# A change to a kernel

A Trainium2 kernel in Tile. Each change is traced through the code before it is run; then its result is given, and at the end why.

## The reference

~~~python
import jax, jax.numpy as jnp
from jax import lax
import numpy as np
D_MODEL = 2048
BATCH = 1
SEQ = 512
DEPTH = 1
D_RWKV = D_MODEL // 2
D_POOL = D_MODEL - D_RWKV
HEAD_SIZE = 64
N_HEADS = D_RWKV // HEAD_SIZE
DECAY_LORA = 64
ICLR_LORA = 64
VRES_LORA = 32
POOL_WINDOWS = (2, 4, 8, 16)
N_POOL_GROUPS = len(POOL_WINDOWS)
POOL_GROUP_DIM = D_POOL // N_POOL_GROUPS
D_PLE = 256
N_SHIFT = 3 * D_RWKV + DECAY_LORA + ICLR_LORA
N_IN = N_SHIFT + D_RWKV + 2 * D_POOL
RMS_EPS = 1e-6
GN_EPS = 64e-5
KK_EPS = 1e-12
kernel_name = "hybrid_rwkv7_multiscale_pool_trunk"
def rms_norm(x, g):
    xf = x.astype(jnp.float32)
    y = xf * lax.rsqrt(jnp.mean(xf * xf, axis=-1, keepdims=True) + RMS_EPS)
    return (y * g.astype(jnp.float32)).astype(x.dtype)
def token_shift(s):
    return jnp.pad(s, ((0, 0), (1, 0), (0, 0)))[:, :-1]
def wkv7_scan(r, w, k, v, kk, a):
    B, T, H, N = r.shape
    def step(S, inp):
        r_t, w_t, k_t, v_t, kk_t, a_t = inp
        sa = jnp.einsum('bhvk,bhk->bhv', S, -kk_t)
        S = (S * w_t[:, :, None, :]
             + sa[..., None] * (kk_t * a_t)[:, :, None, :]
             + v_t[..., None] * k_t[:, :, None, :])
        y_t = jnp.einsum('bhvk,bhk->bhv', S, r_t)
        return S, y_t
    xs = tuple(jnp.moveaxis(t, 1, 0) for t in (r, w, k, v, kk, a))
    S0 = jnp.zeros((B, H, N, N), jnp.float32)
    _, ys = lax.scan(step, S0, xs)
    return jnp.moveaxis(ys, 0, 1)
def head_group_norm(y, w, b):
    B, T, H, N = y.shape
    mean = jnp.mean(y, axis=-1, keepdims=True)
    var = jnp.mean(jnp.square(y - mean), axis=-1, keepdims=True)
    yn = (y - mean) * lax.rsqrt(var + GN_EPS)
    return yn.reshape(B, T, H * N) * w.astype(jnp.float32) + b.astype(jnp.float32)
def causal_multiscale_pool(u):
    B, T, _ = u.shape
    ug = u.astype(jnp.float32).reshape(B, T, N_POOL_GROUPS, POOL_GROUP_DIM)
    c = jnp.cumsum(ug, axis=1)
    pos = jnp.arange(1, T + 1, dtype=jnp.float32)
    means = []
    for g, win in enumerate(POOL_WINDOWS):
        cg = c[:, :, g]
        prev = jnp.pad(cg, ((0, 0), (win, 0), (0, 0)))[:, :T]
        cnt = jnp.minimum(pos, jnp.float32(win))
        means.append((cg - prev) / cnt[None, :, None])
    mean = jnp.stack(means, axis=2)
    return mean - ug
def setup_inputs(seed: int = 0) -> dict:
    key = jax.random.key(seed)
    ks = jax.random.split(key, 24)
    f32 = jnp.float32
    nrm = lambda k, s, sc: jax.random.normal(k, s, f32) * sc
    L = DEPTH
    return {
        "x": nrm(ks[0], (BATCH, SEQ, D_MODEL), 1.0),
        "p": nrm(ks[1], (DEPTH, BATCH, SEQ, D_PLE), 1.0),
        "norm_g": 1.0 + nrm(ks[2], (L, D_MODEL), 0.02),
        "w_in": nrm(ks[3], (L, D_MODEL, N_IN), D_MODEL ** -0.5),
        "mu": jax.random.uniform(ks[4], (L, N_SHIFT), f32),
        "w0": jax.random.uniform(ks[5], (L, D_RWKV), f32, minval=-6.0, maxval=1.0),
        "w_up": nrm(ks[6], (L, DECAY_LORA, D_RWKV), 0.1 * DECAY_LORA ** -0.5),
        "a0": nrm(ks[7], (L, D_RWKV), 0.1),
        "a_up": nrm(ks[8], (L, ICLR_LORA, D_RWKV), 0.1 * ICLR_LORA ** -0.5),
        "v0": nrm(ks[9], (L - 1, D_RWKV), 0.1),
        "v_down": nrm(ks[10], (L - 1, D_RWKV, VRES_LORA), D_RWKV ** -0.5),
        "v_up": nrm(ks[11], (L - 1, VRES_LORA, D_RWKV), 0.5 * VRES_LORA ** -0.5),
        "k_k": 0.85 + nrm(ks[12], (L, D_RWKV), 0.02),
        "k_a": 1.0 + nrm(ks[13], (L, D_RWKV), 0.02),
        "r_k": nrm(ks[14], (L, N_HEADS, HEAD_SIZE), 0.1),
        "ln_w": 1.0 + nrm(ks[15], (L, D_RWKV), 0.02),
        "ln_b": nrm(ks[16], (L, D_RWKV), 0.01),
        "w_pool": nrm(ks[17], (L, N_POOL_GROUPS, POOL_GROUP_DIM, POOL_GROUP_DIM), POOL_GROUP_DIM ** -0.5),
        "pool_scale": 0.5 + nrm(ks[18], (L, D_POOL), 0.05),
        "w_out": nrm(ks[19], (L, D_MODEL, D_MODEL), D_MODEL ** -0.5),
        "w_ple": nrm(ks[20], (L, D_PLE, D_MODEL), D_PLE ** -0.5),
        "w_pg": nrm(ks[21], (L, D_MODEL, D_MODEL), D_MODEL ** -0.5),
        "b_pg": nrm(ks[22], (L, D_MODEL), 0.01),
        "final_g": 1.0 + nrm(ks[23], (D_MODEL,), 0.02),
    }
def reference(x, p, norm_g, w_in, mu, w0, w_up, a0, a_up, v0, v_down, v_up, k_k, k_a, r_k,
              ln_w, ln_b, w_pool, pool_scale, w_out, w_ple, w_pg, b_pg, final_g):
    B, T, _ = x.shape
    dt = x.dtype
    f32 = jnp.float32
    v_first = None
    o1 = D_RWKV
    o2 = 2 * D_RWKV
    o3 = 3 * D_RWKV
    o4 = o3 + DECAY_LORA
    for i in range(DEPTH):
        h = rms_norm(x, norm_g[i])
        z = jnp.einsum('btd,dn->btn', h, w_in[i])
        zs = z[..., :N_SHIFT]
        g_rwkv = z[..., N_SHIFT:N_SHIFT + D_RWKV]
        u = z[..., N_SHIFT + D_RWKV:N_SHIFT + D_RWKV + D_POOL]
        g_pool = z[..., N_SHIFT + D_RWKV + D_POOL:]
        zs = zs + (token_shift(zs) - zs) * mu[i]
        r = zs[..., :o1]
        k = zs[..., o1:o2]
        v = zs[..., o2:o3]
        wd = zs[..., o3:o4]
        ad = zs[..., o4:]
        w_loglog = -jax.nn.softplus(-(w0[i] + jnp.tanh(wd) @ w_up[i])) - 0.5
        decay = jnp.exp(-jnp.exp(w_loglog.astype(f32)))
        a = jax.nn.sigmoid(a0[i] + ad @ a_up[i])
        if i == 0:
            v_first = v
        else:
            nu = jax.nn.sigmoid(v0[i - 1] + (v @ v_down[i - 1]) @ v_up[i - 1])
            v = v + (v_first - v) * nu
        kk = (k * k_k[i]).astype(f32).reshape(B, T, N_HEADS, HEAD_SIZE)
        kk = kk / jnp.maximum(jnp.linalg.norm(kk, axis=-1, keepdims=True), KK_EPS)
        k = k * (1.0 + (a - 1.0) * k_a[i])
        rh = r.astype(f32).reshape(B, T, N_HEADS, HEAD_SIZE)
        kh = k.astype(f32).reshape(B, T, N_HEADS, HEAD_SIZE)
        vh = v.astype(f32).reshape(B, T, N_HEADS, HEAD_SIZE)
        ah = a.astype(f32).reshape(B, T, N_HEADS, HEAD_SIZE)
        wh = decay.reshape(B, T, N_HEADS, HEAD_SIZE)
        y = wkv7_scan(rh, wh, kh, vh, kk, ah)
        y = head_group_norm(y, ln_w[i], ln_b[i])
        bonus = jnp.sum(rh * kh * r_k[i].astype(f32), axis=-1, keepdims=True) * vh
        y_rwkv = (y + bonus.reshape(B, T, D_RWKV)).astype(dt) * jax.nn.silu(g_rwkv)
        d = causal_multiscale_pool(u).astype(dt)
        y_pool = jnp.einsum('btgc,gcd->btgd', d, w_pool[i]).reshape(B, T, D_POOL)
        y_pool = y_pool * pool_scale[i] * jax.nn.silu(g_pool)
        y_mix = jnp.concatenate([y_rwkv, y_pool], axis=-1)
        x = x + jnp.einsum('btc,cd->btd', y_mix, w_out[i])
        gate = jax.nn.sigmoid(jnp.einsum('btd,de->bte', x, w_pg[i]) + b_pg[i])
        x = x + gate * jnp.einsum('btq,qd->btd', p[i], w_ple[i])
    return rms_norm(x, final_g)
_drawn_inputs = setup_inputs
def setup_inputs(seed=0):
    import zlib
    import numpy as np
    out = dict(_drawn_inputs(seed))
    spreads = {}
    factors = {'norm_g': 3.573,
     'w_up': 52.104,
     'a0': 3.607,
     'a_up': 3.809,
     'k_k': 200.0,
     'k_a': 7.509,
     'ln_w': 64.0,
     'ln_b': 200.0,
     'pool_scale': 21.985,
     'b_pg': 200.0,
     'final_g': 23.773,
     'p': 8.0,
     'w_ple': 8.0,
     'w_pg': 8.0}
    for name, (base, spread) in spreads.items():
        noise = np.random.default_rng([zlib.crc32(name.encode()), seed]).standard_normal(out[name].shape)
        drawn = base * np.exp(spread * noise) if base else spread * noise
        out[name] = __import__('jax').numpy.asarray(drawn.astype(out[name].dtype))
    for name, factor in factors.items():
        out[name] = (out[name] * factor).astype(out[name].dtype)
    return out
~~~

## The kernel

This version passes the check below. Parts that the changes do not touch are left out, as marked.

~~~python
import math
from contextlib import ExitStack
import concourse.bass as bass
import concourse.tile as tile
from concourse import mybir
from concourse.masks import make_identity
from concourse._compat import with_exitstack
F32 = mybir.dt.float32
F32R = mybir.dt.float32r
I32 = mybir.dt.int32
AF = mybir.ActivationFunctionType
ALU = mybir.AluOpType
P = 128
T = 512
D = 2048
KT = D // P
NT = T // P
DR = 1024
NJ = DR // P
LORA = 64
C = 64
NCH = T // C
DPLE = 256
WINDOWS = (2, 4, 8, 16)
O_R, O_K, O_V, O_L, O_G = 0, DR, 2 * DR, 3 * DR, 3 * DR + 128
O_U, O_GP = O_G + DR, O_G + 2 * DR
KAPPA = math.exp(-0.5)
CK = 4
@with_exitstack
def trunk_kernel(ctx: ExitStack, tc: tile.TileContext, x, p, norm_g, w_in, mu, w0, w_up, a0, a_up,
                 k_k, k_a, r_k, ln_w, ln_b, w_pool, pool_scale, w_out, w_ple, w_pg, b_pg, final_g, out):
    nc = tc.nc
    PSUM = bass.MemoryType.PSUM
    x, p, w_in, w_out, w_ple, w_pg = x[0], p[0, 0], w_in[0], w_out[0], w_ple[0], w_pg[0]
    out = out[0]
    cst = ctx.enter_context(tc.tile_pool(name="cst", bufs=1))
    dram = ctx.enter_context(tc.tile_pool(name="dram", bufs=2, space=bass.MemoryType.DRAM))
    wp = ctx.enter_context(tc.tile_pool(name="wp", bufs=4))
    hp = ctx.enter_context(tc.tile_pool(name="hp", bufs=1))
    s2 = ctx.enter_context(ExitStack())
    psA = s2.enter_context(tc.tile_pool(name="psA", bufs=2, space=PSUM))
    psM = s2.enter_context(tc.tile_pool(name="psM", bufs=3, space=PSUM))
    sx = ctx.enter_context(ExitStack())
    xp = sx.enter_context(tc.tile_pool(name="xp", bufs=4))
    psX = sx.enter_context(tc.tile_pool(name="psX", bufs=3, space=PSUM))
    xs = []
    def load_x(tt, parts):
        xt = xp.tile([P, D], F32, name=f"xt{tt}", tag="xt")
        w_ = D // parts
        for i in range(parts):
            nc.sync.dma_start(out=xt[:, i * w_:(i + 1) * w_], in_=x[tt * P:(tt + 1) * P, i * w_:(i + 1) * w_])
        xs.append(xt)
    load_x(0, 4)
    ngr = xp.tile([KT, P], F32, name="ngr", bufs=1)
    nc.sync.dma_start(out=ngr, in_=norm_g[0].rearrange("(r c) -> r c", c=P))
    load_x(1, 4)
    epsr = cst.tile([P, 1], F32, name="epsr")
    nc.gpsimd.memset(epsr, 1e-6)
    warm = cst.tile([P, 1], F32, name="warm")
    nc.scalar.activation(warm, epsr, AF.Sqrt)
    ident = cst.tile([P, P], F32, name="ident")
    make_identity(nc, ident)
    def keep_if(ap, pattern, cmp, base, mult, fill=0.0):
        nc.gpsimd.affine_select(out=ap, in_=ap, pattern=pattern, compare_op=cmp, fill=fill,
                                base=base, channel_multiplier=mult)
    blkf = xp.tile([P, P], F32, name="blkf", bufs=1)
# ... lines 67 to 69 left out
    blk = cst.tile([P, P], F32R, name="blk")
    nc.vector.tensor_copy(blk, blkf)
    seg = cst.tile([P, T], F32, name="seg")
    nc.gpsimd.memset(seg, 1.0)
    nc.gpsimd.memset(seg.rearrange("p (c t) -> p c t", t=C)[:, :, 0:1], 0.0)
    msk = cst.tile([P, 3, C], F32, name="msk")
# ... lines 76 to 80 left out
    i32 = cst.tile([P, 8, 32], F32, name="i32")
# ... lines 82 to 89 left out
    for n_, _, r_ in names:
        col[n_] = nr
        nr += r_
    prow = xp.tile([nr, P], F32, name="prow", bufs=1)
    prm = cst.tile([P, nr], F32, name="prm")
    ngc = cst.tile([P, KT], F32, name="ngc")
    dprm = cst.tile([P, 25 + 9 * 8], F32, name="dprm")
    def pc(n_, i):
        return prm[:, col[n_] + i:col[n_] + i + 1]
    def dp(o, i):
        return dprm[:, o + i:o + i + 1]
    hhi = hp.tile([P, KT, T], F32R, name="hhi", tag="ahi")
    hlo = hp.tile([P, KT, T], F32R, name="hlo", tag="alo")
    def wsplit(src, kt, n, nm):
        raw = wp.tile([P, kt, n], F32, name=f"raw_{nm}", tag="raw")
        nc.sync.dma_start(out=raw, in_=src)
        hi = wp.tile([P, kt, n], F32R, name=f"whi_{nm}", tag="whi")
        lo = wp.tile([P, kt, n], F32R, name=f"wlo_{nm}", tag="wlo")
        nc.scalar.copy(hi, raw)
        nc.vector.tensor_tensor(lo, raw, hi.bitcast(F32), ALU.subtract)
        return hi, lo
    def split(hi, lo, src):
        c_ = nc.scalar.copy(hi, src)
        nc.vector.tensor_tensor(lo, src, hi.bitcast(F32), ALU.subtract)
        return c_
    def rsqrt(y, v, t):
        nc.vector.tensor_scalar(y.bitcast(I32), v.bitcast(I32), -0.5, float(0x5F3759DF), ALU.mult, ALU.add)
        nc.vector.tensor_scalar(v, v, -0.5, None, ALU.mult)
        for _ in range(3):
            if v.shape[-1] * v.shape[1] == 1:
                nc.vector.scalar_tensor_tensor(t, y, v, y, ALU.mult, ALU.mult)
            else:
                nc.vector.tensor_tensor(t, y, v, ALU.mult)
                nc.vector.tensor_tensor(t, t, y, ALU.mult)
            nc.vector.scalar_tensor_tensor(y, t, 1.5, y, ALU.add, ALU.mult)
    pin = [False]
    def mm(*a, **k):
        i = nc.tensor.matmul(*a, **k)
        return tc.keep_in_program_order(i) if pin[0] else i
    def tr(*a):
        i = nc.tensor.transpose(*a)
        return tc.keep_in_program_order(i) if pin[0] else i
    def mm3(ps, wh, wl, xh, xl, first, last):
        mm(ps, wh, xh, start=first, stop=False)
        mm(ps, wh, xl, start=False, stop=False)
        return mm(ps, wl, xh, start=False, stop=last)
    plan, ready = [], {}
    def plan_cols(c0, nm):
        for c in range(KT // CK):
            plan.append((nm, c, w_in[c * CK * P:(c + 1) * CK * P, c0:c0 + P].rearrange("(k p) n -> p k n", p=P), CK, P))
    def chunk(nm, c, ahead=2):
        while (nm, c) not in ready or ahead > 0:
            if (nm, c) in ready:
                ahead -= 1
            if not plan:
                break
            n_, c_, src, kt, w_ = plan.pop(0)
            if (n_, c_) not in ready:
                ready[n_, c_] = wsplit(src, kt, w_, f"{n_}_{c_}")
        return ready.pop((nm, c))
    yd = dram.tile([KT, P, T], F32, name="yd", bufs=1)
    LORD = (2, "l", "l", "l", "l", 3)
# ... lines 152 to 154 left out
    EC = 512
# ... lines 156 to 164 left out
    pled = dram.tile([T, D], F32, name="pled", bufs=1)
# ... lines 166 to 185 left out
    def load_l():
        n_, c_, src, kt, w_ = plan.pop(0)
        raw = wp.tile([P, kt, w_], F32, name=f"raw_{n_}_{c_}", tag="raw")
        nc.sync.dma_start(out=raw, in_=src)
        lraw.append(raw)
# ... lines 191 to 195 left out
    for n_, src, r_ in names:
        flat = src[0].rearrange("h n -> (h n)") if n_ == "r_k" else src[0]
        nc.sync.dma_start(out=prow[col[n_]:col[n_] + r_, :], in_=flat.rearrange("(r c) -> r c", c=P))
    WPOS, SPOS = (5, 7, 9, 11), (5, 10)
    def stats(tt, parts=2):
        w_ = D // parts
        ss = xp.tile([P, parts], F32, name=f"ss{tt}", tag="ss")
        for i in range(parts):
            cs = slice(i * w_, (i + 1) * w_)
            junk = xp.tile([P, w_], F32, name=f"junk{tt}_{i}", tag=f"junk{i % 2}", bufs=2)
# ... lines 206 to 210 left out
        rs = xp.tile([P, 1], F32, name=f"rs{tt}", tag="rs")
# ... lines 212 to 221 left out
    pt = psM.tile([P, T], F32, name="pt_prm", tag="m")
# ... lines 223 to 225 left out
    zl = psA.tile([P, T], F32, name="zl", tag="acc")
    def half(hf):
        return slice(256 * hf, 256 * hf + 256)
    def xt_half(hf, d):
        hc = half(hf)
        pt = (psM, psX)[d % 2].tile([P, T], F32, name=f"pt_h{hf}_{d}", tag="mx"[d % 2])
        for i in range(2):
            src = xs[2 * hf + i][:, d * P:(d + 1) * P]
            nc.tensor.transpose(pt[:, i * P:(i + 1) * P], src, ident)
        nc.scalar.activation(hhi[:, d, hc], pt[:, 0:256], AF.Copy, scale=ngc[:, d:d + 1])
        nc.vector.scalar_tensor_tensor(hlo[:, d, hc], pt[:, 0:256], ngc[:, d:d + 1], hhi[:, d, hc].bitcast(F32),
                                       ALU.mult, ALU.subtract)
    def z_half(hf, d):
        hc = half(hf)
        wh, wl = wl_[d // CK]
        mm3(zl[:, hc], wh[:, d % CK, :], wl[:, d % CK, :], hhi[:, d, hc], hlo[:, d, hc], d == 0, d == KT - 1)
    wl_ = []
    for d in range(KT):
        xt_half(0, d)
        if d in WPOS:
            c = len(wl_)
            wh = wp.tile([P, CK, P], F32R, name=f"whi_l_{c}", tag="whi")
            wl = wp.tile([P, CK, P], F32R, name=f"wlo_l_{c}", tag="wlo")
# ... lines 249 to 257 left out
    pt = psM.tile([P, T], F32, name="pt_prm", tag="m")
# ... lines 259 to 262 left out
    for g, win in enumerate(WINDOWS):
        t_ = cst.tile([P, win], F32, name=f"rc{g}")
# ... lines 265 to 267 left out
    def derived(o, n_, cnt, m_, a_):
        nc.vector.tensor_scalar(dprm[:, o:o + cnt], prm[:, col[n_]:col[n_] + cnt], m_, a_, ALU.mult, ALU.add)
# ... lines 270 to 280 left out
    pp = spp.enter_context(tc.tile_pool(name="pp", bufs=2))
    s2a = ctx.enter_context(ExitStack())
    rw = s2a.enter_context(tc.tile_pool(name="rw", bufs=1))
    psS = s2a.enter_context(tc.tile_pool(name="psS", bufs=1, space=PSUM))
    psY = s2a.enter_context(tc.tile_pool(name="psY", bufs=2, space=PSUM))
    pin[0] = True
    wab = {}
    def load_ab(j):
        jc = slice(j * P, (j + 1) * P)
        w2 = []
        for nm, src in (("u", w_up), ("a", a_up)):
            raw = rw.tile([P, P], F32, name=f"{nm}r{j}", tag=f"l{nm}r")
            for h in range(2):
                nc.scalar.dma_start(out=raw[64 * h:64 * h + 64, :], in_=src[0, :, jc])
            w2.append((raw, rw.tile([P, P], F32R, name=f"{nm}s{j}", tag=f"l{nm}s")))
        wab[j] = w2
    load_ab(0)
    sbd = [rw.tile([P, P], F32, name=f"sbd{i}") for i in range(2)]
    zsp = [rw.tile([P, P], F32, name=f"zs{i}") for i in range(2)]
    uaz = [rw.tile([P, P], F32R, name=f"uaz{i}") for i in range(2)]
# ... lines 301 to 304 left out
    def shifted(ps, dst, mi):
        nc.scalar.activation(dst, ps, AF.Copy, scale=dp(0, mi))
        nc.vector.scalar_tensor_tensor(dst[:, 1:T], ps[:, 0:T - 1], pc("mu", mi), dst[:, 1:T], ALU.mult, ALU.add)
    def silu2(ps, dst):
        nc.scalar.activation(dst, ps, AF.Tanh, scale=0.5)
        nc.vector.scalar_tensor_tensor(dst, dst, 1.0, ps, ALU.add, ALU.mult)
    la = rw.tile([P, T], F32, name="la", tag="t", bufs=4)
    shifted(zl, la, 24)
    nc.scalar.activation(la[0:64, :], la[0:64, :], AF.Tanh)
    lal = rw.tile([P, T], F32R, name="lal")
    hh = []
    for nm, rows in (("u", slice(0, 64)), ("a", slice(64, 128))):
        dup = rw.tile([P, T], F32, name=f"dup_{nm}", tag="t", bufs=4)
        for h in range(2):
            nc.scalar.dma_start(out=dup[64 * h:64 * h + 64, :], in_=la[rows, :])
        t_ = rw.tile([P, T], F32R, name=f"{nm}hh")
# ... lines 321 to 326 left out
    def zcols(ps, nm):
        for c in range(KT // CK):
            wh, wl = chunk(nm, c)
            for k in range(CK):
                kk = c * CK + k
                mm3(ps, wh[:, k, :], wl[:, k, :], hhi[:, kk, :], hlo[:, kk, :], kk == 0, kk == KT - 1)
                place[0] = 3 * (kk + 1)
                yield 3
    def pool_unit(n):
        g, i = n // 4, n % 2
        win = WINDOWS[g]
        ps = psA.tile([P, T], F32, name=f"zb{n}", tag="acc")
        yield from zcols(ps, f"b{n}")
        if n % 4 < 2:
            u_ = pp.tile([P, T], F32, name=f"u{n}", tag="u")
# ... lines 342 to 344 left out
            while w_ < win:
                n_ = pp.tile([P, T], F32, name=f"sw{n}_{w_}", tag="sw")
# ... lines 347 to 351 left out
            if i == 0:
                dhl[g] = (pp.tile([P, 2, T], F32R, name=f"dh{g}", tag="dh", bufs=1),
                          pp.tile([P, 2, T], F32R, name=f"dl{g}", tag="dl", bufs=1))
# ... lines 355 to 358 left out
        sgp = pp.tile([P, T], F32, name=f"sgp{n}", tag="sgp", bufs=1)
        silu2(ps, sgp)
        pq = psM.tile([P, T], F32, name=f"pp{n}", tag="m")
# ... lines 362 to 369 left out
    def embed_unit(ec):
        ws = [chunk(f"e{ec}_{k}", 0) for k in range(2)]
        for tt in range(NT):
            ts_ = slice(tt * P, (tt + 1) * P)
            pq = (psA, psM)[tt % 2].tile([P, EC], F32, name=f"pple{ec}_{tt}", tag=("acc", "m")[tt % 2])
# ... lines 375 to 382 left out
            t_ = pp.tile([P, EC], F32, name=f"ple{ec}_{tt}", tag=("u", "sw")[tt % 2])
# ... lines 384 to 386 left out
    def stream():
        for kind, nm, j in jobs:
# ... lines 389 to 394 left out
            if kind == "p":
                for k in range(2):
                    pt = psM.tile([P, T], F32, name=f"ppt{k}", tag="m")
                    for tt in range(NT):
                        tr(pt[:, tt * P:(tt + 1) * P], pn[0][:, tt, k * P:(k + 1) * P], ident)
                    a_ = rw.tile([P, T], F32R, name=f"phi{k}", tag=("sk", "sr")[k], bufs=2)
                    b_ = rw.tile([P, T], F32R, name=f"plo{k}", tag=("sv", "sg")[k], bufs=2)
# ... lines 402 to 405 left out
            ps = psA.tile([P, T], F32, name=f"z{nm}{j}", tag="acc")
            yield from zcols(ps, f"{nm}{j}")
            t_ = rw.tile([P, T], F32, name=f"s{nm}{j}", tag=f"s{nm}", bufs=2)
# ... lines 409 to 415 left out
    def pump(n):
        debt[0] += n
        while debt[0] > 0:
            c = next(big, None)
            if c is None:
                debt[0] = 0
                return
            debt[0] -= c
    def pump_to(n):
        debt[0] += n
        unit, half = sum(HC), HC[2]
        off = (place[0] + debt[0]) % unit
        debt[0] += min((-off, half - off, unit - off), key=abs)
        pump(0)
    def need(nm, j):
        while (nm, j) not in zt:
            if next(big, None) is None:
                assert (nm, j) in zt
        return zt[nm, j]
    pws, kks, late = {}, {}, [None]
    H1, H2, H3, H4, H5, HE = 6, 12, 20, 8, 13, 40
    def decay_and_rate(j):
        (ur, us), (ar_, as_) = wab.pop(j)
        for raw, st, z_, lo, hi in ((ur, us, uaz[0], slice(64, 128), slice(0, 64)),
                                    (ar_, as_, uaz[1], slice(0, 64), slice(64, 128))):
            nc.scalar.copy(st, raw)
            nc.scalar.copy(z_[hi, :], raw[hi, :])
            nc.vector.tensor_tensor(st[lo, :], raw[lo, :], st[lo, :].bitcast(F32), ALU.subtract)
        ps = psM.tile([P, T], F32, name=f"pu{j}", tag="m")
        mm(ps, us, uhh, start=True, stop=False)
        mm(ps, uaz[0], lal, start=False, stop=True)
        sig = rw.tile([P, T], F32, name=f"sig{j}", tag="t", bufs=4)
        nc.scalar.activation(sig, ps, AF.Tanh, scale=0.5, bias=dp(81, j))
        nc.vector.tensor_scalar(sig, sig, 0.5, 0.5, ALU.mult, ALU.add)
        nc.vector.tensor_tensor_scan(sig, seg, sig, 0.0, ALU.mult, ALU.add)
        pw = rw.tile([P, NCH, C + 1], F32, name=f"pw{j}", tag="pw", bufs=2)
        ipw = rw.tile([P, NCH, C], F32, name=f"ipw{j}", tag="ipw")
        nc.gpsimd.memset(pw[:, :, 0:1], 1.0)
        sig3 = sig.rearrange("p (c t) -> p c t", t=C)
        nc.scalar.activation(pw[:, :, 1:C + 1], sig3, AF.Exp, scale=-KAPPA)
        nc.scalar.activation(ipw, sig3, AF.Exp, scale=KAPPA)
        ps = psM.tile([P, T], F32, name=f"pa{j}", tag="m")
        mm(ps, as_, ahh, start=True, stop=False)
        mm(ps, uaz[1], lal, start=False, stop=True)
        tha = rw.tile([P, T], F32, name=f"tha{j}", tag="tha")
        nc.scalar.activation(tha, ps, AF.Tanh, scale=0.5, bias=dp(25, j))
        pws[j] = (pw, ipw, tha)
    st_ = {}
    def prepare_key(j):
        k_ = need("k", j)
        kk = rw.tile([P, T], F32, name=f"kk{j}", tag="kk")
        nc.scalar.activation(kk, k_, AF.Square, scale=pc("k_k", j))
        kqh = rw.tile([P, T], F32R, name=f"kqh{j}", tag="t", bufs=4)
        kql = rw.tile([P, T], F32R, name=f"kql{j}", tag="t", bufs=4)
        split(kqh, kql, kk)
        kks[j] = (kk, kqh, kql)
    def norm_key(j):
        kk, kqh, kql = kks[j]
        ps = psM.tile([P, T], F32, name=f"pss{j}", tag="m")
        mm(ps, blk, kqh, start=True, stop=False)
        mm(ps, blk, kql, start=False, stop=True)
        late[0] = nc.vector.tensor_scalar(kk, ps, 1e-24, None, ALU.max)
    def scale_key(j):
        k_, kk = need("k", j), kks[j][0]
        nc.vector.reciprocal(kk, kk)
        nc.vector.scalar_tensor_tensor(kk, k_, pc("k_k", j), kk, ALU.mult, ALU.mult)
        kks[j] = kk
    def prepare(j):
        k_, r_, v_ = need("k", j), need("r", j), need("v", j)
        pw, ipw, tha = pws.pop(j)
        kk = kks.pop(j)
        if j + 1 < NJ:
            load_ab(j + 1)
        ar = rw.tile([P, NCH // 2, 4, C], F32, name=f"ar{j}", tag="ar", bufs=2)
        bk = rw.tile([P, NCH // 2, 4, C], F32, name=f"bk{j}", tag="bk")
        k4 = kk.rearrange("p (q c t) -> p q c t", c=2, t=C)
        pw4 = pw.rearrange("p (q c) t -> p q c t", c=2)
        i4 = ipw.rearrange("p (q c) t -> p q c t", c=2)
        kp = rw.tile([P, T], F32, name=f"kp{j}", tag="kp")
        nc.vector.tensor_scalar(kp, tha, dp(33, j), dp(41, j), ALU.mult, ALU.add)
        nc.vector.tensor_tensor(kp, kp, k_, ALU.mult)
        nc.vector.tensor_scalar(tha, tha, 0.5, 0.5, ALU.mult, ALU.add)
        nc.vector.tensor_tensor(ar[:, :, 0::3, :], r_.rearrange("p (q c t) -> p q c t", c=2, t=C),
                                pw4[:, :, :, 1:C + 1], ALU.mult)
        nc.vector.tensor_tensor(bk[:, :, 0::3, :], kp.rearrange("p (q c t) -> p q c t", c=2, t=C), i4, ALU.mult)
        nc.vector.scalar_tensor_tensor(ar[:, :, 1:3, :], k_.rearrange("p (q c t) -> p q c t", c=2, t=C), dp(89, j),
                                       pw4[:, :, :, 0:C], ALU.mult, ALU.mult)
        nc.vector.tensor_tensor(kk, kk, tha, ALU.mult)
        nc.vector.tensor_tensor(bk[:, :, 1:3, :], k4, i4, ALU.mult)
        nc.vector.scalar_tensor_tensor(kp, r_, dp(49, j), kp, ALU.mult, ALU.mult)
        kph = rw.tile([P, T], F32R, name=f"kph{j}", tag="t", bufs=4)
        kpl = rw.tile([P, T], F32R, name=f"kpl{j}", tag="t", bufs=4)
        split(kph, kpl, kp)
        bkd = dram.tile([P, NCH * P], F32, name=f"bkd{j}", tag="bkd")
        nc.sync.dma_start(out=bkd, in_=bk.rearrange("p q s c -> p (q s c)"))
        st_[j] = dict(pw=pw, ar=ar, bk=bk, bkd=bkd, v_=v_, kp=(kph, kpl))
    bkn = rw.tile([P, NCH, P], F32, name="bkn")
    def turn_key(j, hf):
        cs = slice(4 * hf, 4 * hf + 4)
        nc.vector.transpose(bkn[:, cs, :].rearrange("p c (b k) -> p (c b) k", k=32),
                            st_[j]["bg"][:, cs, :, :].rearrange("p c b k -> p (c b) k"))
    def scores(j):
        ar, bk, v_ = (st_[j][n_] for n_ in ("ar", "bk", "v_"))
        kph, kpl = st_[j].pop("kp")
        mt = rw.tile([P, 2, 8, 2, C], F32, name=f"mt{j}", tag="mt", bufs=2)
        pm = [[psM.tile([P, T], F32, name=f"pm{j}_{par}0", tag="m"),
               psY.tile([P, T], F32, name=f"pm{j}_{par}1", tag="y")] for par in range(2)]
        for par in range(2):
            for q in range(4):
                for h in range(2):
                    rows = slice(64 * h, 64 * h + 64)
                    mm(pm[par][h][:, q * P:(q + 1) * P], bk[rows, q, 2 * par:2 * par + 2, :],
                       ar[rows, q, 2 * par:2 * par + 2, :], start=True, stop=True)
        for par in range(2):
# ... lines 530 to 533 left out
        ps = psM.tile([P, T], F32, name=f"pbo{j}", tag="m")
        mm(ps, blk, kph, start=True, stop=False)
        mm(ps, blk, kpl, start=False, stop=True)
        bv = rw.tile([P, T], F32, name=f"bv{j}", tag="bv", bufs=2)
        nc.vector.tensor_tensor(bv, ps, v_, ALU.mult)
        nd = dram.tile([2, 2, 8, 32, 32], F32, name=f"nd{j}", tag="nd")
        for par in range(2):
# ... lines 541 to 546 left out
        for i in range(2):
            t_ = rw.tile([P, 16, 32], F32, name=f"n32{j}_{i}", tag=("kk", "kp")[i])
            n_ = nc.sync.dma_start(out=t_, in_=nd[:, :, :, 16 * i:16 * i + 16, :].rearrange(
                "a b u r c -> (a b u) r c").unsqueeze(0).to_broadcast([4, 32, 16, 32]))
            nb.append(t_)
        bg = rw.tile([P, NCH, 4, 32], F32, name=f"bg{j}", tag="bk")
        with tc.issue_after(n_.ins):
            for q in range(4):
                nc.sync.dma_start(out=bg[32 * q:32 * q + 32],
                                  in_=st_[j]["bkd"].rearrange("(b k) (c q i) -> q k c b i", b=4, q=4, i=32)[q])
        st_[j].update(mt=mt, nb=nb, bv=bv, bg=bg)
    def invert(j):
        nb = st_[j].pop("nb")
        xw = rw.tile([P, 8, 32], F32, name=f"xw{j}", tag="xw")
        tm = rw.tile([P, 8, 32], F32, name=f"tm{j}", tag="tm")
        for s in range(31):
            n_, w_ = s // 4 + 1, 31 - s
            xin = i32 if s == 0 else xw
            nc.vector.tensor_tensor(tm[:, 0:n_, 0:w_], xin[:, 0:n_, s:s + 1].to_broadcast([P, n_, w_]),
                                    nb[s // 16][:, s % 16:s % 16 + 1, s + 1:32].to_broadcast([P, n_, w_]), ALU.mult)
            if s == 0:
                nc.gpsimd.tensor_copy(xw, i32)
            nc.vector.tensor_tensor(xw[:, 0:n_, s + 1:32], xw[:, 0:n_, s + 1:32], tm[:, 0:n_, 0:w_], ALU.add)
            yield
        xd = dram.tile([2, 2, 8, 8, 4, 32], F32, name=f"xd{j}", tag="xd")
        for q in range(4):
            nc.sync.dma_start(out=xd[:, :, :, :, q, :].rearrange("a b u i c -> (a b u) i c"),
                              in_=xw[32 * q:32 * q + 32])
        x1 = rw.tile([P, 8, C], F32, name=f"x1{j}", tag="x1", bufs=2)
        nc.gpsimd.memset(x1, 0.0)
        for par in range(2):
            pb = 64 * (1 - par)
            for b in range(2):
                nc.sync.dma_start(out=x1[pb + 32 * b:pb + 32 * b + 32, :, 32 * b:32 * b + 32],
                                  in_=xd[par, b].rearrange("u i q c -> (i q) u c"))
        st_[j]["x1"] = x1
    def gather(j):
        d = st_[j]
        v_, mt = d.pop("v_"), d["mt"]
        if j + 1 < NJ:
            prepare_key(j + 1)
            decay_and_rate(j + 1)
        uv = rw.tile([P, NCH, P], F32, name=f"uv{j}", tag="uv")
        ps = psY.tile([P, T], F32, name=f"pv{j}", tag="y")
        for tt in range(NT):
            tr(ps[:, tt * P:(tt + 1) * P], v_[:, tt * P:(tt + 1) * P], ident)
        pv = ps.rearrange("p (t c) -> p t c", c=P)
        nc.scalar.copy(uv[0:64, 0::2, :], pv[0:64])
        nc.scalar.copy(uv[64:128, 1::2, :], pv[64:128])
        if j == 0:
            turn_key(0, 0)
            turn_key(0, 1)
        pump(H4)
        d.update(uv=uv)
        if j + 1 < NJ:
            norm_key(j + 1)
        pump(H5)
        pump(HX)
        x1 = d["x1"]
        def units(fn):
            for u in range(8):
                for par in range(2):
                    fn(u, par, 64 * (1 - par))
        y1 = rw.tile([P, 8, 32], F32, name=f"y1{j}", tag="tm")
        with tc.issue_after(late[0].ins):
            yt = [nc.vector.transpose(y1[pb:pb + 32], x1[pb:pb + 32, :, 0:32]) for pb in (0, 64)]
        if j + 1 < NJ:
            with tc.issue_after(yt[0].ins), tc.issue_after(yt[1].ins):
                scale_key(j + 1)
        ps3 = psM.tile([P, 8, 32], F32, name=f"pq2{j}", tag="m")
        units(lambda u, par, pb: mm(ps3[pb + 32:pb + 64, u, :],
                                                  mt[pb:pb + 32, par, u, 1 - par, 32:64],
                                                  y1[pb:pb + 32, u, :], start=True, stop=True,
                                                  tile_position=(pb, pb + 32)))
        q2t = rw.tile([P, 8, 32], F32, name=f"q2{j}", tag="xw")
        with tc.high_priority(offset=HP):
            for pb in (0, 64):
                nc.scalar.copy(q2t[pb + 32:pb + 64], ps3[pb + 32:pb + 64])
        psv = psM.tile([P, 8, C], F32, name=f"pmv{j}", tag="m")
        units(lambda u, par, pb: mm(psv[pb:pb + 64, u, :], mt[64 - pb:128 - pb, par, u, 1 - par, :],
                                    uv[64 - pb:128 - pb, 2 * (u // 2) + par, 64 * (u % 2):64 * (u % 2) + 64],
                                    start=True, stop=True))
        ps4 = psM.tile([P, 8, 32], F32, name=f"px2{j}", tag="m")
        units(lambda u, par, pb: mm(ps4[pb:pb + 32, u, :], q2t[pb + 32:pb + 64, u, :],
                                                  x1[pb + 32:pb + 64, u, 32:64], start=True, stop=True,
                                                  tile_position=(pb + 32, pb)))
        for pb in (0, 64):
            nc.scalar.copy(x1[pb:pb + 32, :, 32:64], ps4[pb:pb + 32])
        mv = rw.tile([P, 4, P], F32, name=f"mv{j}", tag="mv")
        nc.scalar.copy(zsp[0][64:128, :].rearrange("p (h t) -> p h t", h=2), psv[64:128, 0:2, :])
        nc.scalar.copy(mv.rearrange("p q (h t) -> p (q h) t", h=2), psv)
        d["mv"] = mv
        pump(H1)
        if pending:
            pending.pop()()
        pump(H1)
    def recur(j, work, between):
        d = st_.pop(j)
        pw, ar, mt, bv, uv, mv, x1 = (d[n_] for n_ in ("pw", "ar", "mt", "bv", "uv", "mv", "x1"))
        hop = [0]
        HC1, HC2, HC3 = HC
        lead = [None]
        def step():
            hop[0] += 1
            if hop[0] > HS:
                with tc.issue_after(lead[0].ins):
                    for _ in range(HN):
                        next(work, None)
        ysb = rw.tile([P, NT, P], F32, name=f"ysb{j}", tag="t", bufs=4)
        pys = {}
        for ch in range(NCH):
# ... lines 658 to 662 left out
            if ch % 4 == 0:
                pys[ch // 4] = psY.tile([P, T], F32, name=f"py{j}_{ch}", tag="y")
            py = pys[ch // 4]
            zs = zsp[par]
            if ch > 0:
                mm(py[:, sl], ar[:, q, 2 * par:2 * par + 2, :], cur, start=ch in (1, 4), stop=True,
                                 skip_group_check=True)
                with tc.high_priority(offset=HP):
                    lead[0] = nc.vector.tensor_tensor(zs[pb:pb + 64], py[pb:pb + 64, sl], mv[pb:pb + 64, q, :],
                                                      ALU.add)
                step()
                pump(HC1)
            if ch == NCH - 1 and j + 1 < NJ:
                with tc.issue_after(lead[0].ins):
                    turn_key(j + 1, 0)
                    turn_key(j + 1, 1)
            psu = psS.tile([P, T], F32, name=f"pu{j}_{ch}", tag="s")
            mm(psu[:, 0:P], x1[:, 2 * q:2 * q + 2, :], zs, start=True, stop=True)
            for h in range(2):
                hc = slice(64 * h, 64 * h + 64)
                with tc.high_priority(offset=HP):
                    nc.scalar.copy(uv[pb:pb + 64, ch, hc], psu[hc, hc])
            step()
            pump(HC2)
            if ch < NCH - 1:
                pss = psS.tile([P, T], F32, name=f"ps{j}_{ch}", tag="s")
                mm(pss[:, 0:P], bkn[:, ch, :], uv[:, ch, :], start=True, stop=True)
                for h in range(2):
                    hc = slice(64 * h, 64 * h + 64)
                    with tc.high_priority(offset=HP):
                        if ch == 0:
                            lead[0] = nc.vector.tensor_scalar(nxt[hc, hc], pss[hc, hc], pcc[hc], None, ALU.mult)
                        else:
                            lead[0] = nc.vector.scalar_tensor_tensor(nxt[hc, hc], pss[hc, hc], pcc[hc], s0p[hc, :],
                                                                     ALU.mult, ALU.add)
                s0p = rw.tile([P, C], F32, name=f"s0p{j}_{ch}", tag="s0p", bufs=2)
                pcn = pw[:, ch + 1, C:C + 1]
# ... lines 700 to 725 left out
        st = rw.tile([P, 8, 6], F32, name=f"st{j}", tag="st")
        mvr = rw.tile([P, 8, 2], F32, name=f"mvr{j}", tag="mvr")
        y8 = ysb.rearrange("p q (h c) -> p (q h) c", h=2)
        for i in range(8):
            nc.vector.bn_stats(st[:, i, :], y8[:, i, :])
        for i in range(8):
            nc.vector.bn_aggr(mvr[:, i, :], st[:, i, :])
        rs8 = rw.tile([P, 8, 1], F32, name=f"rs8{j}", tag="rs8")
        ve8 = rw.tile([P, 8, 1], F32, name=f"ve8{j}", tag="ve8")
        nc.vector.tensor_scalar(ve8, mvr[:, :, 1:2], 64e-5, None, ALU.add)
        nt8 = rw.tile([P, 8, 1], F32, name=f"nt8{j}", tag="nt8")
        rsqrt(rs8, ve8, nt8)
        for i in range(8):
            nc.vector.tensor_scalar(y8[:, i, :], y8[:, i, :], mvr[:, i, 0:1], rs8[:, i, :],
                                    ALU.subtract, ALU.mult)
        def finish():
            sg = need("g", j)
            ps = psM.tile([P, T], F32, name=f"pyt{j}", tag="m")
            for tt in range(NT):
                tr(ps[:, tt * P:(tt + 1) * P], ysb[:, tt, :], ident)
            yo = rw.tile([P, T], F32, name=f"yo{j}", tag="t", bufs=4)
            nc.scalar.activation(yo, ps, AF.Identity, scale=dp(57, j), bias=dp(65, j))
            nc.vector.tensor_tensor(yo, yo, bv, ALU.add)
            nc.vector.tensor_tensor(yo, yo, sg, ALU.mult)
            nc.scalar.dma_start(out=yd[j], in_=yo)
        pending.append(finish)
    HC, HT, HX = (6, 9, 9), 130, 13
    HS, HN = 5, 2
    HP = 1000
    pending = []
# ... lines 756 to 769 left out
    for j in range(NJ):
        def between():
            pump(H3 if j + 1 < NJ else HC[2])
            if j + 1 < NJ:
                scores(j + 1)
                pump_to(H2)
        if j + 1 == NJ:
            pn.append(rw.tile([P, NT, DPLE], F32, name="pn", tag="ar", bufs=2))
            for h in range(2):
                nc.scalar.dma_start(out=pn[0][:, 2 * h:2 * h + 2, :],
                                    in_=p[256 * h:256 * h + 256, :].rearrange("(t p) q -> p t q", p=P))
        if j + 1 < NJ:
            prepare(j + 1)
        recur(j, invert(j + 1) if j + 1 < NJ else iter(()), between)
        if j + 1 < NJ:
            gather(j + 1)
    pump(HE)
    pending.pop()()
    s2a.close()
    psB = ctx.enter_context(tc.tile_pool(name="psB", bufs=3, space=PSUM))
    lp = ctx.enter_context(tc.tile_pool(name="lp", bufs=1))
    sy = ctx.enter_context(ExitStack())
    ymp = sy.enter_context(tc.tile_pool(name="ymp", bufs=1))
    yhi = ymp.tile([P, KT, T], F32R, name="yhi")
    ylo = ymp.tile([P, KT, T], F32R, name="ylo")
    AHEAD = 6
    def load_y(k):
        t_ = ymp.tile([P, T], F32, name=f"yin{k}", tag="yin", bufs=AHEAD)
        nc.scalar.dma_start(out=t_, in_=yd[k])
        split(yhi[:, k, :], ylo[:, k, :], t_)
    for k in order[:AHEAD]:
# ... lines 801 to 803 left out
    x2hi = hp.tile([P, KT, T], F32R, name="x2hi", tag="ahi")
    x2lo = hp.tile([P, KT, T], F32R, name="x2lo", tag="alo")
    x2d = dram.tile([T, D], F32, name="x2d", bufs=1)
    KEEP, LATE = 8, 4
    TP = 40
    nacc = [0]
    def acc_tile(nm):
        nacc[0] += 1
        pool, tag = (psB, "accb") if nacc[0] % 5 in (1, 2, 3) else (psA, "acc")
        return pool.tile([P, EC], F32, name=nm, tag=tag)
    def proj(w, hi_, lo_, ec, nm, ks=range(KT), tts=range(NT), keep=None, aside=None):
        acc = {tt: acc_tile(f"acc_{nm}{ec}_{tt}") for tt in tts}
        for i, k in enumerate(ks):
# ... lines 817 to 819 left out
            if (f"{nm}{ec}_{k}", 0) in ready:
                wh, wl = ready.pop((f"{nm}{ec}_{k}", 0))
            elif nm == "o" and ec == 0 and i < 4:
                wh, wl = chunk(f"{nm}{ec}_{k}", 0)
            elif keep is None or LATE <= i < KT - KEEP:
                wh, wl = wsplit(src, 1, EC, f"{nm}{ec}_{k}")
            else:
                raw = wp.tile([P, 1, EC], F32, name=f"raw_{nm}{ec}_{k}", tag="raw")
                nc.sync.dma_start(out=raw, in_=src)
                if i < 2:
                    if i == 0:
                        two = [pp.tile([P, 2, EC], F32R, name=f"{g}k", tag=g, bufs=1) for g in ("dh", "dl")]
                    wh, wl = (g[:, i:i + 1, :] for g in two)
                else:
                    own = i < KT - 4
                    wh, wl = ((kp_ if own else wp).tile([P, 1, EC], F32R, name=f"{g}k{k}",
# ... lines 836 to 844 left out
            if aside is not None and i == 2:
                with tc.issue_after(e_.ins):
                    hi = aside()
                with tc.issue_after(hi.ins):
                    recall(0, lp)
        return acc
    ples = {}
    def recall(ec, pool):
        ples[ec] = []
        for tt in range(NT):
            t_ = pool.tile([P, EC], F32, name=f"pler{ec}_{tt}", tag="ple", bufs=4)
            nc.scalar.dma_start(out=t_, in_=pled[tt * P:(tt + 1) * P, ec * EC:(ec + 1) * EC])
            ples[ec].append(t_)
    for ec in range(D // EC):
        es = slice(ec * EC, (ec + 1) * EC)
        acc = proj(w_out, yhi, ylo, ec, "o", order)
        x2 = []
        for tt in range(NT):
            rows = slice(tt * P, (tt + 1) * P)
            t_ = pp.tile([P, EC], F32, name=f"x2_{ec}_{tt}", tag=("u", "sw")[tt // 2])
            nc.scalar.dma_start(out=t_, in_=x[rows, es])
            nc.vector.tensor_tensor(t_, acc[tt], t_, ALU.add)
            nc.scalar.dma_start(out=x2d[rows, es], in_=t_)
            x2.append(t_)
        def turn(ec=ec, x2=x2):
            for i in range(EC // P):
                pt = psM.tile([P, T], F32, name=f"px2_{ec}_{i}", tag="m")
                for tt in range(NT):
                    nc.tensor.transpose(pt[:, tt * P:(tt + 1) * P], x2[tt][:, i * P:(i + 1) * P], ident)
                hi = split(x2hi[:, 4 * ec + i, :], x2lo[:, 4 * ec + i, :], pt)
            return hi
# ... lines 876 to 878 left out
    with tc.tile_pool(name="fp", bufs=2) as fp, tc.tile_pool(name="kp_", bufs=1) as kp_:
        x3 = [fp.tile([P, D], F32, name=f"x3_{tt}", bufs=1) for tt in range(NT)]
        ssq = [fp.tile([P, D // EC + 1], F32, name=f"ssq{tt}", bufs=1) for tt in range(NT)]
        LAST = D // EC - 1
        WIDE, ENDS = 256, 6
        kept = {}
        def vectors(ec):
            es = slice(ec * EC, (ec + 1) * EC)
            bB = fp.tile([P, EC], F32, name=f"bB{ec}", tag="bB")
            nc.scalar.dma_start(out=bB, in_=b_pg[0:1, es].to_broadcast([P, EC]))
            gB = fp.tile([P, EC], F32, name=f"gB{ec}", tag="gB")
            nc.scalar.dma_start(out=gB, in_=final_g[es].unsqueeze(0).to_broadcast([P, EC]))
            return bB, gB
        sq = [None]
        def behind(i, of):
            tc.add_manual_dep(i.ins, of.ins.name, mybir.DependencyInfo(mybir.DependencyClass.NoSync,
                                                                       mybir.DependencyReason.DATA))
        def gate(acc, ec, tt, cs, part, begun=None):
# ... lines 897 to 903 left out
            else:
                all_ = (lp if ec == LAST else fp).tile([P, EC], F32, name=f"gt{ec}_{tt}", **(
# ... lines 906 to 924 left out
        def mean(tt, parts):
            rs = fp.tile([P, 1], F32, name=f"frs{tt}", tag="frs")
            nc.vector.tensor_reduce(rs, ssq[tt][:, 0:parts], mybir.AxisListType.X, ALU.add)
            nc.vector.tensor_scalar(rs, rs, 1.0 / D, 1e-6, ALU.mult, ALU.add)
            return rs
        def root(tt, rs):
            if tt < NT - 1:
                sq[0] = nc.scalar.activation(rs, rs, AF.Sqrt)
            else:
                nc.scalar.activation(rs, ssq[tt][:, LAST + 1:LAST + 2], AF.Sqrt, bias=rs, scale=1.0 / D)
            if tt < NT - 1:
                with tc.issue_after(sq[0].ins):
                    nc.scalar.activation(warm, epsr, AF.Tanh)
            nc.vector.reciprocal(rs, rs)
            return rs
# ... lines 940 to 955 left out
        def fetch(ec, tt):
            x2_ = fp.tile([P, EC], F32, name=f"x2r{ec}_{tt}", tag="x2r", bufs=4)
            nc.scalar.dma_start(out=x2_, in_=x2d[tt * P:(tt + 1) * P, ec * EC:(ec + 1) * EC])
            pre[tt] = (x2_, ple[tt])
# ... lines 960 to 977 left out
        for tt in range(NT):
            ts_ = slice(tt * P, (tt + 1) * P)
            def products(a_, ks, hc, first=False, last=True):
                for k in ks:
                    wh, wl = kept[k]
                    mm3(a_, x2hi[:, k, ts_], x2lo[:, k, ts_], wh[:, 0, hc], wl[:, 0, hc], first and k == ks[0],
                        last and k == ks[-1])
# ... lines 985 to 1008 left out
_INS = ["x", "p", "norm_g", "w_in", "mu", "w0", "w_up", "a0", "a_up", "k_k", "k_a", "r_k", "ln_w", "ln_b",
        "w_pool", "pool_scale", "w_out", "w_ple", "w_pg", "b_pg", "final_g"]
def kernel(**inputs):
# ... lines 1012 to 1016 left out
    for name in _INS:
        a = _np.ascontiguousarray(inputs[name])
        arrays[f"in_{name}_dram"] = a
        args.append(nc.dram_tensor(f"in_{name}_dram", a.shape, mybir.dt.from_np(a.dtype), kind="ExternalInput").ap())
    args.append(nc.dram_tensor("out_dram", (1, T, D), F32, kind="ExternalOutput").ap())
# ... lines 1022 to 1026 left out
~~~

## The check

Each version is built for the chip and then run in the instruction-level simulator with its race detector on. The run must end, and the outputs must be finite and agree with the reference within bounds. A version can fail by a data race, a semaphore race, a deadlock, NaN or inf, wrong values, a read of memory that it has not written, or a refusal by the build. The simulator fills memory that was never written with NaN and refuses most reads of bytes that still belong to an earlier tile. Tile gives a tile its slot at its first write; tiles of one tag take their slots in the order in which the code first writes them, while other ready work may be reordered; a deadlock over slots is found when the kernel is built. The race detector takes semaphore waits and drains, with what follows from them, as order. Queue order serves between TensorE's matmuls and transposes, except in the row-tile case below; on another engine it does not order a compute instruction's write after an earlier compute instruction's read, whatever the distance. It also counts as data races, when nothing orders them, two engines on one PSUM bank and 32-partition quadrant, reads included; two matmuls from different row tiles of one tiling mode into one bank and quadrant; and two Pool instructions in which different Q7 cores both read or both write the same 16 partitions, the cores being counted from each operand's start partition. A wait on an engine's compute instruction covers its earlier compute instructions. Most reads of SBUF or PSUM bytes last written under another tensor's name are refused, padding included.

## Change 1, to the kernel above

~~~diff
--- before.py
+++ after.py
@@ -501,8 +501,11 @@
         nc.vector.scalar_tensor_tensor(ar[:, :, 1:3, :], k_.rearrange("p (q c t) -> p q c t", c=2, t=C), dp(89, j),
                                        pw4[:, :, :, 0:C], ALU.mult, ALU.mult)
         nc.vector.tensor_tensor(kk, kk, tha, ALU.mult)
-        nc.vector.tensor_tensor(bk[:, :, 1:3, :], k4, i4, ALU.mult)
-        nc.vector.scalar_tensor_tensor(kp, r_, dp(49, j), kp, ALU.mult, ALU.mult)
+        made = nc.vector.tensor_tensor(bk[:, :, 1:3, :], k4, i4, ALU.mult)
+        with tc.issue_after(made.ins):
+            nc.vector.scalar_tensor_tensor(kp, r_, dp(49, j), kp, ALU.mult, ALU.mult)
+            if gates:
+                gates.pop()()
         kph = rw.tile([P, T], F32R, name=f"kph{j}", tag="t", bufs=4)
         kpl = rw.tile([P, T], F32R, name=f"kpl{j}", tag="t", bufs=4)
         split(kph, kpl, kp)
@@ -610,8 +613,10 @@
         y1 = rw.tile([P, 8, 32], F32, name=f"y1{j}", tag="tm")
         with tc.issue_after(late[0].ins):
             yt = [nc.vector.transpose(y1[pb:pb + 32], x1[pb:pb + 32, :, 0:32]) for pb in (0, 64)]
+        with tc.issue_after(yt[0].ins), tc.issue_after(yt[1].ins):
+            end = normed.pop()() if normed else yt[1]
         if j + 1 < NJ:
-            with tc.issue_after(yt[0].ins), tc.issue_after(yt[1].ins):
+            with tc.issue_after(yt[0].ins), tc.issue_after(end.ins):
                 scale_key(j + 1)
         ps3 = psM.tile([P, 8, 32], F32, name=f"pq2{j}", tag="m")
         units(lambda u, par, pb: mm(ps3[pb + 32:pb + 64, u, :],
@@ -638,7 +643,7 @@
         d["mv"] = mv
         pump(H1)
         if pending:
-            pending.pop()()
+            gates.append(pending.pop()())
         pump(H1)
     def recur(j, work, between):
         d = st_.pop(j)
@@ -735,9 +740,15 @@
         nc.vector.tensor_scalar(ve8, mvr[:, :, 1:2], 64e-5, None, ALU.add)
         nt8 = rw.tile([P, 8, 1], F32, name=f"nt8{j}", tag="nt8")
         rsqrt(rs8, ve8, nt8)
-        for i in range(8):
-            nc.vector.tensor_scalar(y8[:, i, :], y8[:, i, :], mvr[:, i, 0:1], rs8[:, i, :],
-                                    ALU.subtract, ALU.mult)
+        def scale():
+            for i in range(8):
+                last = nc.vector.tensor_scalar(y8[:, i, :], y8[:, i, :], mvr[:, i, 0:1], rs8[:, i, :],
+                                               ALU.subtract, ALU.mult)
+            return last
+        if j + 1 < NJ:
+            normed.append(scale)
+        else:
+            scale()
         def finish():
             sg = need("g", j)
             ps = psM.tile([P, T], F32, name=f"pyt{j}", tag="m")
@@ -745,14 +756,16 @@
                 tr(ps[:, tt * P:(tt + 1) * P], ysb[:, tt, :], ident)
             yo = rw.tile([P, T], F32, name=f"yo{j}", tag="t", bufs=4)
             nc.scalar.activation(yo, ps, AF.Identity, scale=dp(57, j), bias=dp(65, j))
-            nc.vector.tensor_tensor(yo, yo, bv, ALU.add)
-            nc.vector.tensor_tensor(yo, yo, sg, ALU.mult)
-            nc.scalar.dma_start(out=yd[j], in_=yo)
+            def gate_out():
+                nc.vector.tensor_tensor(yo, yo, bv, ALU.add)
+                nc.vector.tensor_tensor(yo, yo, sg, ALU.mult)
+                nc.scalar.dma_start(out=yd[j], in_=yo)
+            return gate_out
         pending.append(finish)
     HC, HT, HX = (6, 9, 9), 130, 13
     HS, HN = 5, 2
     HP = 1000
-    pending = []
+    pending, normed, gates = [], [], []
     need("k", 0)
     need("r", 0)
     prepare_key(0)
@@ -784,7 +797,7 @@
         if j + 1 < NJ:
             gather(j + 1)
     pump(HE)
-    pending.pop()()
+    pending.pop()()()
     s2a.close()
     psB = ctx.enter_context(tc.tile_pool(name="psB", bufs=3, space=PSUM))
     lp = ctx.enter_context(tc.tile_pool(name="lp", bufs=1))
~~~

### Trace

**1. The diff, hunk by hunk.**
- `prepare`: names the `bk[:, :, 1:3, :]` product `made`. The `kp` product goes behind it, and `gates.pop()()` is called if `gates` holds anything. Through the closure this touches tiles `yo` (tag "t"), `bv`, `sg` and DRAM `yd`.
- `gather`, after the `y1` transposes: runs `normed.pop()()`, which touches `ysb`, `mvr`, `rs8`. `scale_key` is then queued behind `end`.
- `gather`, near its end: `gates.append(pending.pop()())`.
- `recur`: the eight `y8` scalings become `scale()`, appended to `normed` for j < 7 and called at once for j = 7.
- `finish`: its last two Vector instructions and the `yd[j]` DMA become `gate_out`, which is returned.
- The lists: `pending, normed, gates = [], [], []`.
- After the loop: `pending.pop()()()`.
- No shape, PSUM bank, pool tag or explicit semaphore is altered.

**2. `issue_after(made.ins)` in `prepare`.** Can this edge close a cycle? `made` is a Vector instruction traced earlier in the same function. The block's Vector instructions are the `kp` product and, inside `gate_out`, a sum and a product on `yo`. The DMA is issued from `nc.scalar`, so the edge does not bind it. Nothing that `made` needs (`k4`, `i4`) comes from `yo`. The edges run forward only.

**3. `scale` moved into `gather`.** `recur(j)` runs in iteration j and `gather(j+1)` follows in the same iteration, so `normed.pop()()` finds `scale` for j there for j = 0..6. On any call of `gather(0)` ahead of the loop `normed` is empty and `end = yt[1]`, a Vector instruction. `last` is bound after eight trips and is returned, so `end.ins` exists. For j = 7 `scale()` runs immediately.

Does `finish` transpose `ysb` before it is scaled? In `gather(j+1)` the `normed.pop()()` line stands above `gates.append(pending.pop()())`. The `tr(ps..., ysb[:, tt, :], ident)` reads are therefore traced after the in-place writes and carry that dependency.

**4. Do `mvr` and `rs8` survive until the deferred `scale`?** Both are rw tiles with one buffer and are next written in `recur(j+1)`, one iteration later. `scale` of j has been traced by then, in `gather(j+1)`. That ordering is enough for the slot release.

**5. Tag "t", four slots.** First writes run, for a middle period with J = 4: `kph4`, `kpl4` in `prepare(4)`; `ysb3` in `recur(3)`; `kqh5`, `kql5`, `sig5` in `gather(4)`; `yo3` in `finish`; then `kph5`, `kpl5` in `prepare(5)`.

Live at the tightest point: `ysb3`, `kqh5`, `kql5`, `sig5`, which is four. Does `yo3` find a slot? The `kq` pair is released by `norm_key(5)`, and `ysb3` by the transposes that feed `yo3`. Then `yo3` lives on to `prepare(5)`, where its `gate_out` is traced before `kph5`. Live there are at most `yo3`, `kph5`, `kpl5`. Four slots suffice, and no tile waits for one whose last reader is traced later.

**6. `bv`, `bufs=2`.** `bv3` is read by `gate_out` 3 in `prepare(5)`. The write of `bv5`, which reuses its slot, comes in `scores(5)` inside `recur(4)`, after `prepare(5)`. In order.

**7. `sg`, `bufs=2`.** `sg3` is now held through one more `pump(H1)`, 6 units out of 48 for a column block, plus the start of `prepare(5)`. Could `sg5` be first written inside that window? The job order is in left-out lines, so this is not decided here. `sg5` would have to run nearly two blocks ahead of its use.

**8. Counting `gates` over the whole loop.** The only producer is `gates.append(pending.pop()())` in `gather`; the only consumer is `gates.pop()()` in `prepare`.
- Iteration j = 0: `prepare(1)` finds `gates` empty. `recur(0)` appends `finish` 0. `gather(1)` runs it: `gates = [gate_out 0]`.
- Iteration j = 1: `prepare(2)` pops and runs `gate_out` 0, so `yd[0]` is written. `gather(2)` leaves `[gate_out 1]`.
- Iteration j = 4: `prepare(5)` runs `gate_out` 3; `gather(5)` leaves `[gate_out 4]`.
- Iteration j = 6: `prepare(7)` runs `gate_out` 5, so `yd[5]` is written. `recur(6)` appends `finish` 6, and `gather(7)` runs it, leaving `[gate_out 6]`.
- Iteration j = 7: `if j + 1 < NJ: prepare(j + 1)` is 8 < 8, false, so no `prepare` runs. `recur(7)` appends `finish` 7. No `gather` runs.
- After the loop: `pending.pop()()()` takes `finish` 7, calls it and calls the returned `gate_out` 7. `yd[7]` is written.

Is `gate_out` 6 called anywhere else? `gates` is a name that the diff introduces, and every added line is printed in it. Left-out lines are unchanged and belong to a version without that list. `gate_out` 6 remains in the list when tracing ends.

**9. What is lost.** `nc.scalar.dma_start(out=yd[j], in_=yo)` with j = 6 is never emitted, nor are the Vector instructions with `bv` and `sg`. `yo6` is written by its activation and read by nobody. Its slot is freed after that write, so this does not itself stall the build.

**10. Who else could write `yd[6]`?** `yd` is `dram.tile([KT, P, T], F32, name="yd", bufs=1)`. Row blocks 0..7 come from `finish`, one per j of the RWKV half (`NJ = 8`); the other eight belong to the pool half, whose writing lines are left out. The `yd` slot is its own, so the 128 × 512 words of block 6 were never written under any name.

**11. Who reads it?** `load_y(k)` issues `nc.scalar.dma_start(out=t_, in_=yd[k])` and then `split(yhi[:, k, :], ylo[:, k, :], t_)`. `yhi` and `ylo` have KT = 16 planes, and the first output projection, `proj(w_out, yhi, ylo, ec, "o", order)`, contracts over `order`. That list is built in a left-out line; a contraction of 2048 channels needs all 16 planes, block 6 among them. Plane 6 is therefore fetched from unwritten DRAM. The simulator holds NaN there, and without a refusal at the read the NaN would pass through `split` and the matmuls into every output column.

**12. Weighing.** The slots, the scaling and the Vector edges close. Only the `sg` window in step 7 stays open, and it is merely possible. The missing `gate_out` 6 is certain on every schedule, since it is settled while the kernel is traced. It is met first as a DMA read of `yd[6]`, memory never written; the NaN that could follow is its consequence. The forecast is a failure by an unwritten read, with NaN as the neighbouring label.

Verdict before the run: it reads memory that it has not written, or goes out of bounds (chance of passing: 3 in 100).

### Result

The version produced NaN or inf.

~~~text
NonfiniteError: yd_136 has 65536 nan elements, 100%
~~~

## Trying a fix

Step 8 found it: `gate_out` 6 stays in `gates`. The message's 65536 NaN elements are 128 × 512, one whole `yd` block, as in step 10. Iteration 7 must call it where `prepare` is skipped, before `recur(7)` pumps later jobs that share `sg`'s tag.

~~~diff
--- before.py
+++ after.py
@@ -794,4 +794,6 @@
         if j + 1 < NJ:
             prepare(j + 1)
+        else:
+            gates.pop()()
         recur(j, invert(j + 1) if j + 1 < NJ else iter(()), between)
         if j + 1 < NJ:
~~~

`gather(7)` leaves exactly one entry, so the new branch pops `gate_out` 6 once and writes `yd[6]`; block 7 is still written after the loop. `yo6`, `bv6` and `sg6` get their last use before `recur(7)`, so tag "t" holds few tiles. The remaining risk is the `sg` window of step 7, which depends on left-out job lines, or a slot deadlock that the NaN could not have hidden, since the build had already succeeded. Chance of passing: 91 in 100.

The patched version passed the check.

The run confirms that one call of `gate_out` 6 was missing; the patched version was not run on a chip. The patch cures the fault and gives up nothing. "must call it where `prepare` is skipped" is too strong: `gates.pop()()` after `pump(HE)` would also emit the store, untested. The earlier build did not hold the added call, so its success could not rule out a slot deadlock from that call; the patched build, which succeeded, does. That `recur(7)` pumps jobs sharing `sg`'s tag is a guess at the left-out job order.

## Why change 1 failed

The deciding rule comes from the code: each closure pushed has to be popped, and here a guard skipped the last pop. The NaN fill is the check's rule. Before the change `finish` issued its own store, and `pending.pop()()` after the loop emptied the list. A chip would be harmed: the Vector instructions and the store for block 6 are missing there as well, so the projection would read whatever that DRAM held.

The trace in hindsight. The cause was right, but the predicted form of failure was not. Step 8 decided it by counting pushes and pops through iterations 6 and 7; steps 9 to 11 carried that to the fetch of the unwritten block.

Step 12 is false in "The forecast is a failure by an unwritten read": the run reported NaN, the label that the step called neighbouring.

Steps 7, 10 and 11 met left-out lines: the job order, the pool half's writes and `order`. The `sg` doubt of step 7 is answered for the simulator, because the patched version keeps the same delay for block 3 and passes.

To carry over. When part of a per-iteration closure is deferred to the next iteration through a list, count pushes and pops through the last iterations and the code after the loop, and check that the guard which skips the final consumer does not strand an entry whose work is still needed.
